# A change to a kernel

A Trainium2 kernel in raw Bass. Each change is traced through the code before it is run; then its result is given, and at the end why.

## The inputs

From the reference program:

~~~python
D_MODEL = 1024
BATCH = 1
SEQ = 256
DEPTH = 1
CHUNK = 64
MEM_LEN = 256
CONV_DIM = D_MODEL
CONV_WIDTH = 3
SB_HEADS = 16
SB_HEAD_DIM = 64
SB_DIM = SB_HEADS * SB_HEAD_DIM
SB_BLOCK = 128
X_HEADS = 4
X_HEAD_DIM = 256
X_DIM = X_HEADS * X_HEAD_DIM
N_BRANCH = 3
D_FF = 4 * D_MODEL
EPS = 1e-6
IN_SPLITS = [CONV_DIM, CONV_DIM, CONV_DIM, SB_DIM, SB_DIM, SB_DIM, X_DIM, N_BRANCH * D_MODEL]
IN_COLS = int(sum(IN_SPLITS))
DEPTH_2 = 2
FOX_HEADS = 8
FOX_HEAD_DIM = 64
FOX_WIDTH = FOX_HEADS * FOX_HEAD_DIM
RET_HEADS = 4
RET_HEAD_DIM = 128
RET_WIDTH = RET_HEADS * RET_HEAD_DIM
MIX_WIDTH = FOX_WIDTH + RET_WIDTH
IN_COLS_2 = 3 * FOX_WIDTH + FOX_HEADS + 4 * RET_WIDTH
D_FF_2 = 4 * D_MODEL
Q_BLOCK = 128
RET_CHUNK = 128
ROPE_BASE = 10000.0
LN_EPS = 1e-5
GN_EPS = 1e-5
DEEPNORM_ALPHA = (2 * DEPTH_2) ** 0.25
DEEPNORM_BETA = (8 * DEPTH_2) ** -0.25
_drawn_inputs = setup_inputs
def setup_inputs(seed=0):
    out = dict(first_inputs(seed))
    for name, value in second_inputs(seed + 1).items():
        if name != "x":
            out[name + "_2"] = value
    return out
def setup_inputs(seed=0):
    import zlib
    import numpy as np
    out = dict(_drawn_inputs(seed))
    spreads = {}
    factors = {'g_mix': 2.689,
     'g_mem': 8.0,
     'q_norm_g': 8.0,
     'k_norm_g': 8.0,
     'g_mlp': 3.034,
     'ret_gn_g_2': 8.0}
    for name, (base, spread) in spreads.items():
        noise = np.random.default_rng([zlib.crc32(name.encode()), seed]).standard_normal(out[name].shape)
        drawn = base * np.exp(spread * noise) if base else spread * noise
        out[name] = __import__('jax').numpy.asarray(drawn.astype(out[name].dtype))
    for name, factor in factors.items():
        out[name] = (out[name] * factor).astype(out[name].dtype)
    return out
~~~

## The kernel

This version passes the check below. Parts that the changes do not touch are left out, as marked.

~~~python
import numpy as np
import concourse.bass as bass
from concourse import mybir
from contextlib import ExitStack
F32 = mybir.dt.float32
F32R = mybir.dt.float32r
ALU = mybir.AluOpType
ACT = mybir.ActivationFunctionType
AX = mybir.AxisListType
P = 128
D = 1024
T = 256
# ... lines 13 to 15 left out
LAYERS = 2
EPS_RMS, EPS_LN, EPS_GN = 1e-6, 1e-5, 1e-5
ALPHA = (2 * LAYERS) ** 0.25
# ... lines 19 to 27 left out
HALVES2 = 50
# ... lines 29 to 34 left out
N_MLP, N_END, N_LN = 0, 1, 2
C_ID, C_PAST, C_KEEP, C_ONE, CONSTS1 = 0, 128, 256, 384, 640
C_COS, C_SIN, C_DECAY, C_CAUSAL, CONSTS2 = 0, 128, 384, 1408, 1792
class Steps:
# ... lines 39 to 43 left out
    def settle(self):
        self.eng.wait_ge(self.sem, self.base + self.n)
def build(nc, mem_t, x_t, x, w1, w2, rows1, rows2, rows3, par1, par2, con1, con2, turns, out):
    with ExitStack() as ctx:
        def sb(name, shape, dt=F32):
            return ctx.enter_context(nc.sbuf_tensor(name, shape, dt))
        def sem(name):
            return ctx.enter_context(nc.semaphore(name))
# ... lines 52 to 88 left out
        X = B2[:, :, :].rearrange("p a t -> p (a t)").rearrange("p (m n) -> p m n", m=2)
# ... lines 90 to 92 left out
        ln_rows = [B[:, :, :].rearrange("p a t -> p (a t)").rearrange("p (r n) -> p r n", r=2)
                   for B in (B3, B1)]
        stats = rs[:, 0, 0:64].rearrange("p (m n) -> p m n", m=2)
# ... lines 96 to 114 left out
        decay = con[:, C_DECAY:C_DECAY + 4 * T].rearrange("p (h n) -> p h n", h=4)
        causal = con[:, C_CAUSAL:C_CAUSAL + 384]
        gate_rows = soft[0:FOX_HEADS, 0, 0:T]
        gate_tmp = soft[0:FOX_HEADS, 1, 0:T]
        decays = rs[:, :, :].rearrange("p a t -> p (a t)")[0:FOX_HEADS, 256:512]
        bias = B6[:, :, :].rearrange("p h (t k) -> p h t k", t=2)
        sb_pt = B7[:, 0:3, :].rearrange("p a t -> p (a t)").rearrange("p (h n) -> p h n", h=2)
        fl = spb[:, 0, :, :]
        fpt = spb[:, 1, :, :]
        gps = ctx.enter_context(nc.psum_tensor("gps", [P, 4, 512], F32))
        aps = ctx.enter_context(nc.psum_tensor("aps", [P, 4, 512], F32))
        raw_loaded = [sem("raw_loaded0"), sem("raw_loaded1")]
        x_piece = [sem(f"x_piece{i}") for i in range(4)]
        w_piece = [sem(f"w_piece{i}") for i in range(8)]
# ... lines 129 to 135 stand in the diff
            hd_sq hd_var hd_log hd_r hd_z hd_tr hd_out up_low
            cx_s cx_max cx_exp cx_p cx_t cx_pt cx_o cx_oe ox_hi ox_lo
            mg mg_tr mg_hi mg_lo ffn_relu ffn_sq ffn_hi hidden
            wf_hi_ready wf_lo_ready f_mm f_top f_gate
            f_sp f_decay f_out f_in0 f_in1 fx_s fx_l fx_max fx_e fx_p fx_t fx_pt fx_o fx_ohi fx_oe
            rt_x rt_tr rt_c rg_sig rg_t rn_s rn_m rn_o gn_v gn_log gn_r gn_n gn_y gn_tr gn_hi gn_lo""".split()
        s = {n: sem(n) for n in names}
        block = ctx.enter_context(nc.Block())
        heads_ends = (MK + 1, MK + 3, XQ + 1, XQ + 3)
        heads = sqh
        hd_sum, hd_v, hd_tmp, hd_r0 = (small[:, i, 8:12] for i in range(4))
        hd_a, hd_r = small[:, 2, 12:16], small[:, 3, 12:16]
        def heads_bank(n, j):
            return aps[:, j if n < 3 else 2 + j, :]
        def acc(m, cp):
            return aps[:, 2 * m + cp, :]
        def wo_acc(m, cp):
            return gps[:, ((1, 2), (3, 0))[m][cp], :]
        def chunk(buf, m, j):
            return buf[:, m, 512 * j:512 * (j + 1)]
# ... lines 156 to 163 left out
        def ahead(n):
            return n % 2 == 0 or n == 2 * LAYERS - 1
        def aheads(n):
            return 2 * sum(ahead(i) for i in range(n))
        def residuals(n):
            return 4 * (N_LN + n) - aheads(n)
# ... lines 170 to 195 left out
        @block.sync
        def _(sp):
# ... lines 198 to 202 left out
            for k in range(KT):
                c = slice(k % 4 * 512, k % 4 * 512 + 512)
                sp.dma_start(raw[:, raw_slot(k // 4), c], w1[k // 4][:, c]).then_inc(w_piece[k], 16)
            sp.dma_start(cst[:, :], con1).then_inc(s["cst_loaded"], 16)
            for k in range(4):
                c = slice(k * 512, k * 512 + 512)
# ... lines 209 to 214 left out
            for k in range(4):
                c = slice(k * 512, k * 512 + 512)
# ... lines 217 to 233 left out
            sp.dma_start(X, x.rearrange("(m p) d -> p m d", p=P)).then_inc(s["x_loaded"], 16)
            def load_main(first, last):
                with sp.Fori(first, last) as i:
# ... lines 237 to 246 left out
            for ly in range(LAYERS):
                h0 = ly * HALVES2 + HALVES1
                def load_pair(i):
                    for a in range(2):
                        load(h0, 2 * i + a, w2[ly * HALVES2 + 2 * i + a])
                def load_rows(i):
                    sp.dma_start(ln_rows[i].rearrange("p r n -> p (r n)"),
# ... lines 254 to 269 left out
                load(h0, LFFN, w2[ly * HALVES2 + LFFN])
                sp.wait_ge(s["rn_o"], 2 * ly + 2)
                load_rows(0)
                load(h0, LFFN + 1, w2[ly * HALVES2 + LFFN + 1])
                sp.wait_ge(s["gn_lo"], 2 * ly + 2)
                load_rows(1)
                if ly + 1 < LAYERS:
                    sp.dma_start(lpar[:, :], par2[ly + 1]).then_inc(s["lpar_loaded"], 16)
                load_pair(10)
                load_pair(11)
                with sp.Fori(12, HALVES2 // 2) as i:
                    for a in range(2):
                        sp.wait_ge(s["lo_ready"], i * 2 + (h0 + a - 1))
                        sp.dma_start(raw[:, a, :], w2[i * 2 + (ly * HALVES2 + a)])\
                          .then_inc(raw_loaded[a], 16)
                if ly + 1 < LAYERS:
# ... lines 286 to 293 stand in the diff
        @block.scalar
        def _(act):
            st = Steps(act, s["act_step"])
            def split(h0, l, start=False):
                act.wait_ge(raw_loaded[raw_slot(l)], raw_count(h0, l))
                if not start:
                    act.wait_ge(s["gemm_done"], h0 + (l - 3))
                act.activation(w_hi[:, ring(l), :], raw[:, raw_slot(l), :], ACT.Copy)\
                   .then_inc(s["hi_ready"], 1)
            def split_gates(n):
                act.wait_ge(s["lpar_loaded"], 16 * (n + 1))
                act.activation(wf_hi, lpar[:, W_F:PARAMS2], ACT.Copy).then_inc(s["wf_hi_ready"], 1)
            def bank(l, ringsize=3):
# ... lines 307 to 309 left out
            def evac(dst, src, done, scale=1.0):
                act.wait_ge(s["gemm_done"], done)
                act.activation(dst, src, ACT.Copy, scale=scale).then_inc(s["evac"], 1)
            def rsqrt_start(v, tmp, r0, done):
                st.mark(act.activation(tmp, v, ACT.Ln))
                st.settle()
                act.activation(r0, tmp, ACT.Exp, scale=-0.5).then_inc(done, 1)
# ... lines 317 to 322 left out
            def rms_hi(i, q, nbuf, hi):
                act.wait_ge(s["nt"], i * 4 + (q + 1))
                act.activation(hi[:, 2 * q:2 * q + 2, :], nbuf[:, 2 * q:2 * q + 2, 0:T], ACT.Copy)\
                   .then_inc(s["nhi"], 1)
            def turn_hi(n, i, hi):
                m, j = i // 2, i % 2
                act.wait_ge(s["t_tr"], 4 * n + i + 1)
                act.activation(operand(hi, m, j), four(turned(m, j)), ACT.Copy)\
                   .then_inc(s["nhi"], 1)
            def root_start(i, m):
                act.wait_ge(s["t_var"], 2 * i + m + 1)
                st.mark(act.activation(stats[:, m, 18:19], stats[:, m, 14:15], ACT.Ln))
                st.settle()
                act.activation(stats[:, m, 15:16], stats[:, m, 18:19], ACT.Exp, scale=-0.5)\
                   .then_inc(s["t_log"], 1)
            def mlp_norm():
                def squared(m, j):
                    act.wait_ge(s["resid"], 2 * m + j + 1)
                    act.activation(dump[:, j, :], chunk(X, m, j), ACT.Square, scale=1.0 / 32,
                                   accum_out=stats[:, m, 20 + j:21 + j]).then_inc(s["t_sq"], 1)
                squared(0, 0)
                squared(0, 1)
                root_start(0, 0)
                turn_hi(N_MLP, 0, R_hi)
                squared(1, 0)
                squared(1, 1)
                root_start(0, 1)
                turn_hi(N_MLP, 1, R_hi)
# ... lines 351 to 359 stand in the diff
                            split(*amid)
                        turn_hi(N_LN + n, 2 * m + 1, hi)
            def up_low(h, l, uu, a):
                act.wait_ge(s["gemm_done"], h + (l + 1))
                act.wait_ge(s["ffn_sq"], uu - 1)
                for nt in range(2):
                    act.activation(staged[:, a, nt * T:(nt + 1) * T], wide_bank(a, nt)[:, T:2 * T], ACT.Copy)\
                       .then_inc(s["up_low"], 1)
            def up(uu, par_, a):
                act.wait_ge(s["ffn_sq"], uu + 1)
                t0 = 4 * par_ + 2 * a
                act.activation(Q_hi[:, t0:t0 + 2, :], two(hid_s[:, a, :]), ACT.Copy)\
                   .then_inc(s["ffn_hi"], 1)
            def up_relu(h0, l0, ub, m):
                act.wait_ge(s["gemm_done"], h0 + (l0 + m + 1))
# ... lines 375 to 377 left out
            def up_hi(n, ub, m):
                act.wait_ge(s["up_tr"], 2 * n + m + 1)
                act.activation(Q_hi[:, 0:4, m * P:(m + 1) * P], four(turned(0, m)), ACT.Copy)\
                   .then_inc(s["ffn_hi"], 1)
            def ffn(h0, l0, n):
# ... lines 383 to 404 left out
                for a in range(2):
                    up_low(h0, l0 + 26 + a, ub + (14 + a), a)
                    if n < LAYERS:
                        split(h0, l0 + 30 + a)
                    up(ub + (14 + a), 1, a)
                    if n == LAYERS:
                        split(h0, l0 + 30 + a)
                if n < LAYERS:
# ... lines 413 to 415 left out
            def sb_out(i):
                act.wait_ge(s["sb_o"], i + 1)
                act.activation(Q_hi[:, i, :], gps[:, 3, 0:T], ACT.Copy).then_inc(s["sb_ohi"], 1)
            def sb_full(i):
# ... lines 420 to 423 left out
                act.activation(b[:, :, 128:256], aps[:, 0:2, 128:256], ACT.Copy).then_inc(s["sb_full"], 1)
            def sb_logs(i):
# ... lines 426 to 430 left out
                st.settle()
                st.mark(act.activation(soft[:, :, :], soft[:, :, :], ACT.Exp, scale=-1.0))
                st.settle()
# ... lines 434 to 438 left out
            def sb_copy(i):
# ... lines 440 to 442 left out
                act.activation(sb_pt, aps[:, 2:4, 0:384], ACT.Copy).then_inc(s["sb_pt"], 1)
# ... lines 444 to 454 left out
            def cx_out(h):
                act.wait_ge(s["cx_o"], h + 1)
                act.activation(ox[:, 2 * h:2 * h + 2, :], two(aps[:, 2, :]), ACT.Copy)\
                   .then_inc(s["cx_oe"], 1)
            def cx_copy(h):
# ... lines 460 to 462 left out
                act.activation(xpt, aps[:, 3, :], ACT.Copy).then_inc(s["cx_pt"], 1)
            def cx_exp(h):
# ... lines 465 to 467 left out
                for t in range(2):
                    act.activation(xp[:, t, :], aps[:, h % 2, t * T:(t + 1) * T], ACT.Exp,
                                   bias=small[:, 1, 2 * h + t:2 * h + t + 1], scale=1.0 / 16,
# ... lines 471 to 475 left out
            def front_piece(k):
                c = slice(k % 4 * 512, k % 4 * 512 + 512)
                if k % 2 == 0:
                    act.wait_ge(x_piece[k // 2], 16)
                act.activation(Q_hi[:, k, :], B6[:, k, :], ACT.Identity, scale=par[:, G_MIX + k:G_MIX + k + 1])\
# ... lines 481 to 484 left out
                act.activation(w_hi[:, k // 4, c], raw[:, k // 4, c], ACT.Copy)\
                   .then_inc(s["hi_ready" if k % 4 == 3 else "front_hi"], 1)
            def values_out(j):
                for m in range(2):
                    act.wait_ge(s["gemm_done"], 2 * j + 2)
                    act.activation(chunk(vs, m, j), gps[:, 2 * j + m, :], ACT.Identity,
                                   scale=small[:, 3, 2 + m:3 + m]).then_inc(s["evac"], 1)
# ... lines 492 to 494 left out
            for k in range(4):
                c = slice(k * 512, k * 512 + 512)
# ... lines 497 to 500 left out
                act.activation(w_hi[:, ring(2), c], raw[:, raw_slot(2), c], ACT.Copy)\
# ... lines 502 to 521 left out
            for h in range(SQK, FFN1):
# ... lines 523 to 529 left out
                elif h < CC:
                    act.wait_ge(s["gemm_done"], h + 1)
                    for nt in range(2):
                        act.activation(qk_tile(h, nt), qk_bank(h, nt)[:, T:2 * T], ACT.Copy,
                                       scale=(0.125, 1.0)[h % 2]).then_inc(s["qk_low"], 1)
# ... lines 535 to 551 left out
                elif h < XQ:
                    if (h - MV) % 2:
                        for m in range(2):
                            evac(chunk(vx, m, (h - MV) // 2), bank(h - 1 + m), h + 1)
                elif h < WO1:
                    if (h - 36) % 4 == 1:
                        for m in range(2):
                            act.wait_ge(s["gemm_done"], h + 1)
# ... lines 560 to 566 left out
                if h in (GATED["conv"] + 4, WO1):
                    for m in range(2):
                        j = int(h == WO1)
                        act.wait_ge(s["mg_tr"], 2 * j + m + 1)
                        act.activation(operand(Q_hi, m, j), four(merged_turned(m, j)), ACT.Copy)\
# ... lines 572 to 602 left out
                if CV0 <= h < CV0 + 4:
                    i = h - CV0
                    act.wait_ge(s["gemm_done"], XQ)
                    act.wait_ge(s["conv_y"], i + 1)
                    act.activation(R_hi[:, 2 * i:2 * i + 2, :], y[:, 2 * i:2 * i + 2, :], ACT.Copy)\
# ... lines 608 to 617 left out
                if h == GATED["x"] - 1:
                    act.wait_ge(s["gemm_done"], h + 1)
                    act.wait_ge(s["cx_oe"], X_HEADS)
                    for i in range(4):
                        act.activation(Q_hi[:, 2 * i:2 * i + 2, :], ox[:, 2 * i:2 * i + 2, :], ACT.Copy)\
# ... lines 623 to 630 left out
            for ly in range(LAYERS):
                h0 = ly * HALVES2 + HALVES1
                p = 2 * ly
                g0 = h0 - p
                def fox_softplus():
                    act.wait_ge(s["f_gate"], ly + 1)
                    st.mark(act.activation(gate_tmp, gate_rows, ACT.Abs))
                    st.settle()
                    st.mark(act.activation(gate_tmp, gate_tmp, ACT.Exp, scale=-1.0))
                    st.settle()
                    act.activation(gate_tmp, gate_tmp, ACT.Ln, bias=one_col[0:FOX_HEADS, :]).then_inc(s["f_sp"], 1)
                def fox_out(c):
                    act.wait_ge(s["fx_o"], ly * 4 + c + 1)
                    act.activation(Q_hi[:, c, :], gps[:, 3, 0:T], ACT.Copy).then_inc(s["fx_ohi"], 1)
                def fox_copy(c):
                    act.wait_ge(s["fx_t"], ly * 4 + c + 1)
                    act.activation(fpt, aps[:, 2:4, 0:384], ACT.Copy).then_inc(s["fx_pt"], 1)
# ... lines 648 to 656 left out
                def rotated_out(r):
                    act.wait_ge(s["rt_tr"], ly * 4 + r + 1)
                    act.activation((rq if r < 2 else rk)[:, :, (r % 2) * P:(r % 2 + 1) * P],
                                   four(rotated(r)), ACT.Copy).then_inc(s["rt_c"], 1)
                for l in range(LWO):
# ... lines 662 to 665 left out
                    elif l in (LFQ, LFQ2):
                        evac(fq[:, 0:2, :] if l == LFQ else fq[:, 2:4, :], two(ps), done, scale=0.125)
# ... lines 668 to 672 left out
                    elif l == LRG + 1:
                        for m in range(2):
                            act.wait_ge(s["gemm_done"], done)
# ... lines 676 to 679 left out
                    if l == LFV + 1:
# ... lines 681 to 683 left out
                        split(g0, p + l + 4)
# ... lines 685 to 695 left out
                    if l <= LRV and l != LFV + 1:
                        split(g0, p + l + 4)
# ... lines 698 to 701 left out
                split(g0, p + LWO + 3)
                for m in range(2):
# ... lines 704 to 706 left out
                    st.settle()
                    act.activation(gs[:, 36:40], gs[:, 52:56], ACT.Exp, scale=-0.5).then_inc(s["gn_log"], 1)
                for m in range(2):
                    gs = gn_stats[:, m, :]
                    act.wait_ge(s["gn_r"], ly * 2 + m + 1)
                    for h in range(RET_HEADS):
                        c = slice(h * P, (h + 1) * P)
                        ins = act.activation(ro[:, m, c], retention_out(m)[:, c], ACT.Identity,
                                             scale=gs[:, 44 + h:45 + h], bias=gs[:, 48 + h:49 + h])
                    ins.then_inc(s["gn_n"], 1)
                split(g0, p + LFFN)
                for m in range(2):
                    act.wait_ge(s["gn_tr"], ly * 2 + m + 1)
                    act.activation(operand(Q_hi, m, 1), four(retention_turned(m)), ACT.Copy)\
                       .then_inc(s["gn_hi"], 1)
                split(g0, p + LFFN + 1)
                layer_norm(ly * 2, R_hi, (g0, p + LFFN + 2))
                ffn(g0, p + LFFN, ly + 1)
                if ly + 1 < LAYERS:
                    layer_norm(ly * 2 + 1, H_hi, (g0, p + HALVES2 + LFQ))
# ... lines 727 to 732 stand in the diff
            def split(h0, l):
                dve.wait_ge(s["hi_ready"], h0 + (l + 1))
                dve.tensor_tensor(w_lo[:, ring(l), :], raw[:, raw_slot(l), :],
                                  w_hi[:, ring(l), :].bitcast(F32), ALU.subtract)\
                   .then_inc(s["lo_ready"], 1)
            def split_gates(n):
                dve.wait_ge(s["wf_hi_ready"], n + 1)
                dve.tensor_tensor(wf_lo, lpar[:, W_F:PARAMS2], wf_hi.bitcast(F32), ALU.subtract)\
                   .then_inc(s["wf_lo_ready"], 1)
            def two(ap):
                return ap.rearrange("p (a t) -> p a t", a=2)
            def newton(v, r0, a, r, done):
                st.mark(dve.scalar_tensor_tensor(a, v, -0.5, r0, ALU.mult, ALU.mult))
                st.settle()
                st.mark(dve.tensor_tensor(a, a, r0, ALU.mult))
                st.settle()
                ins = dve.scalar_tensor_tensor(r, a, 1.5, r0, ALU.add, ALU.mult)
                if done is None:
                    st.mark(ins)
                    st.settle()
                else:
                    ins.then_inc(done, 1)
            def square_sums(squared):
                dve.wait_ge(s["nsq"], squared)
                st.mark(dve.tensor_tensor(B5[:, 0:4, :], B5[:, 0:4, :], B5[:, 4:8, :], ALU.add))
                st.settle()
                dve.tensor_tensor(B5[:, 0:2, :], B5[:, 0:2, :], B5[:, 2:4, :], ALU.add)\
# ... lines 760 to 764 left out
            def rms_var(i):
                dve.wait_ge(s["nsum"], i + 1)
                dve.tensor_scalar(rs[:, 2, :], aps[:, 3, 0:T], 1.0 / D, EPS_RMS, ALU.mult, ALU.add)\
                   .then_inc(s["nvar"], 1)
                dve.wait_ge(s["nvar"], i + 1)
            def rms_tile(q, src, nbuf, g):
                for k in (2 * q, 2 * q + 1):
                    ins = dve.scalar_tensor_tensor(nbuf[:, k, 0:T], src[:, k, :], g[:, k:k + 1],
                                                   rs[:, 2, :], ALU.mult, ALU.mult)
                ins.then_inc(s["nt"], 1)
            def rms_lo(i, q, nbuf, hi, lo):
                dve.wait_ge(s["nhi"], i * 4 + (q + 1))
                dve.tensor_tensor(lo[:, 2 * q:2 * q + 2, :], nbuf[:, 2 * q:2 * q + 2, 0:T],
                                  hi[:, 2 * q:2 * q + 2, :].bitcast(F32), ALU.subtract)\
# ... lines 779 to 781 left out
            def root(i, m):
                v, r0, a, r = (stats[:, m, c:c + 1] for c in (14, 15, 16, 17))
                dve.wait_ge(s["t_log"], 2 * i + m + 1)
                newton(v, r0, a, r, None)
            def turn_lo(n, i, hi, lo):
                m, j = i // 2, i % 2
                dve.wait_ge(s["nhi"], 4 * (n + 2) + i + 1)
                dve.tensor_tensor(operand(lo, m, j), four(turned(m, j)),
                                  operand(hi, m, j).bitcast(F32), ALU.subtract)\
                   .then_inc(s["nlo"], 1)
            def residual(m, j, out, scale):
                t = chunk(X, m, j)
                if scale is None:
                    ins = dve.tensor_tensor(t, t, out, ALU.add)
                else:
                    ins = dve.scalar_tensor_tensor(t, t, scale, out, ALU.mult, ALU.add)
                ins.then_inc(s["resid"], 1)
            def sum_done(n, m, j, last):
                if m == 0:
                    dve.wait_ge(s["acc_ready"], 2 * n + j + 1)
                else:
                    dve.wait_ge(s["gemm_done"], last - 1 + j)
            def mlp_norm(last):
                def added(m, j):
                    sum_done(N_MLP, m, j, last)
                    residual(m, j, acc(m, j), None)
                def rooted(m):
                    dve.wait_ge(s["t_sq"], 2 * m + 2)
                    st.settle()
                    dve.tensor_scalar(stats[:, m, 14:15], stats[:, m, 20:21], stats[:, m, 21:22],
                                      EPS_RMS, ALU.add, ALU.add).then_inc(s["t_var"], 1)
                    dve.wait_ge(s["t_var"], m + 1)
                    root(0, m)
                def scaled_chunk(m, j):
                    dve.scalar_tensor_tensor(chunk(scaled, m, j), chunk(X, m, j), stats[:, m, 17:18],
                                             g_mlp[:, 512 * j:512 * (j + 1)], ALU.mult, ALU.mult)\
                       .then_inc(s["t_z"], 1)
# ... lines 819 to 834 left out
            def residual_ahead(n, out, products):
                dve.wait_ge(s["gemm_done"], products)
                for j in range(2):
                    dve.scalar_tensor_tensor(out(1, j), chunk(X, 1, j), ALPHA, out(1, j), ALU.mult, ALU.add)\
                       .then_inc(s["summed"], 1)
            def layer_norm(n, out, hi, lo, last, amid=None):
                i = N_LN + n
                g_row, b_row = ln_rows[n % 2][:, 0, :], ln_rows[n % 2][:, 1, :]
                def summed(m, j):
                    return out(m, j) if m and ahead(n) else chunk(X, m, j)
                def added(m, j):
                    sum_done(i, m, j, last)
                    if not (m and ahead(n)):
                        residual(m, j, out(m, j), ALPHA)
                        dve.wait_ge(s["resid"], residuals(n) + 2 * m + j + 1)
                    st.mark(dve.bn_stats(stats[:, m, 6 * j:6 * j + 6], summed(m, j)))
                def centred(m, j):
                    t = chunk(X, m, j)
                    st.mark(dve.scalar_tensor_tensor(t, summed(m, j), stats[:, m, 12:13],
                                                     g_row[:, 512 * j:512 * (j + 1)],
                                                     ALU.subtract, ALU.mult))
                def finished(m, j):
# ... lines 857 to 868 stand in the diff
                    finished(m, 0)
                    if m and hi is not None:
                        turn_lo(i, 1, hi, lo)
                    centred(m, 1)
                    st.settle()
                    finished(m, 1)
                dve.wait_ge(s["rows_loaded"], 16 * (n + 2))
                added(0, 0)
                added(0, 1)
                rooted(0)
# ... lines 879 to 884 stand in the diff
                    turn_lo(i, 2, hi, lo)
                    split(*amid)
                    turn_lo(i, 3, hi, lo)
            def up(n, uu, a):
                for nt in range(2):
                    t = staged[:, a, nt * T:(nt + 1) * T]
                    dve.wait_ge(s["up_low"], 2 * uu + (nt - 3 - 4 * n))
                    ins = dve.tensor_tensor(t, t, wide_bank(a, nt)[:, 0:T], ALU.add)
                ins.then_inc(s["ffn_relu"], 1)
                dve.wait_ge(s["ffn_relu"], uu + 1)
                dve.scalar_tensor_tensor(hid_s[:, a, :], staged[:, a, :], 0.0, staged[:, a, :], ALU.max, ALU.mult)\
                   .then_inc(s["ffn_sq"], 1)
            def up_lo_part(uu, par_, a):
                t0 = 4 * par_ + 2 * a
                dve.wait_ge(s["ffn_hi"], uu + 1)
                dve.tensor_tensor(Q_lo[:, t0:t0 + 2, :], two(hid_s[:, a, :]),
                                  Q_hi[:, t0:t0 + 2, :].bitcast(F32), ALU.subtract)\
                   .then_inc(s["hidden"], 1)
            def up_square(ub, m):
                dve.wait_ge(s["ffn_relu"], ub + m + 1)
                dve.tensor_tensor(hid_s[:, m, :], staged[:, m, :], staged[:, m, :], ALU.mult)\
                   .then_inc(s["ffn_sq"], 1)
            def up_lo(ub, m):
                dve.wait_ge(s["ffn_hi"], ub + m + 1)
                t = Q_lo[:, 0:4, m * P:(m + 1) * P]
                dve.tensor_tensor(t, four(turned(0, m)),
                                  Q_hi[:, 0:4, m * P:(m + 1) * P].bitcast(F32), ALU.subtract)\
                   .then_inc(s["hidden"], 1)
            def ffn(h0, l0, n):
# ... lines 914 to 935 left out
                for a in range(2):
                    up(n, ub + (14 + a), a)
                    if n < LAYERS:
                        split(h0, l0 + 30 + a)
                    up_lo_part(ub + (14 + a), 1, a)
                    if n == LAYERS:
                        split(h0, l0 + 30 + a)
                if n == LAYERS:
                    residual_ahead(2 * n - 1, acc, h0 + (l0 + 26))
                if n < LAYERS:
# ... lines 946 to 948 left out
            def sb_out(i):
                dve.wait_ge(s["sb_ohi"], i + 1)
                dve.tensor_tensor(Q_lo[:, i, :], gps[:, 3, 0:T], Q_hi[:, i, :].bitcast(F32),
                                  ALU.subtract).then_inc(s["sb_olo"], 1)
            def sb_masked(i):
# ... lines 954 to 958 left out
                dve.tensor_tensor(b[:, :, 0:3:2, :], z[:, :, 0:3:2, :],
                                  past.unsqueeze(1).unsqueeze(1).to_broadcast([P, 2, 2, P]), ALU.add)\
                   .then_inc(s["sb_past"], 1)
            def sb_arg(i):
                b = spb[:, i % 2, :, :]
                dve.wait_ge(s["sb_sp"], i + 1)
                dve.scalar_tensor_tensor(soft[:, :, :], b, 0.0, soft[:, :, :], ALU.max, ALU.add)\
                   .then_inc(s["sb_sum"], 1)
                dve.wait_ge(s["sb_sum"], i + 1)
                for hh in range(2):
                    ins = dve.tensor_tensor_scan(soft[:, hh, ::-1], keep[:, ::-1], soft[:, hh, ::-1], 0.0,
                                                 ALU.mult, ALU.add)
                ins.then_inc(s["sb_suffix"], 1)
                dve.wait_ge(s["sb_suffix"], i + 1)
                dve.tensor_tensor(b, b, soft[:, :, :], ALU.subtract).then_inc(s["sb_arg"], 1)
            def head_var(n):
                dve.wait_ge(s["hd_sq"], n + 1)
                dve.tensor_scalar(hd_v, hd_sum, 1.0 / 256, EPS_RMS, ALU.mult, ALU.add).then_inc(s["hd_var"], 1)
            def head_scale(n):
# ... lines 978 to 981 left out
                for m in range(2):
                    for a in range(2):
                        c = 2 * m + a
                        t = heads[:, m, a * T:(a + 1) * T]
                        ins = dve.tensor_scalar(t, t, hd_r[:, c:c + 1], None, ALU.mult)
                ins.then_inc(s["hd_z"], 1)
            def head_gain(n):
# ... lines 989 to 992 left out
                for j in range(2):
                    dve.tensor_scalar(dst[:, 2 * p:2 * p + 2, j, :], two(heads_bank(n, j)),
                                      par[:, g + j:g + j + 1], None, ALU.mult).then_inc(s["hd_out"], 1)
            def cx_max(h):
                dve.wait_ge(s["cx_s"], h + 1)
                st.mark(dve.tensor_reduce(small[:, 0, 2 * h:2 * h + 2], two(aps[:, h % 2, :]),
                                          AX.X, ALU.max))
                st.settle()
                dve.tensor_scalar(small[:, 1, 2 * h:2 * h + 2], small[:, 0, 2 * h:2 * h + 2],
                                  -1.0 / 16, None, ALU.mult).then_inc(s["cx_max"], 1)
            def cx_scale(h):
                dve.wait_ge(s["cx_exp"], 2 * h + 2)
                st.mark(dve.reciprocal(small[:, 3, 2 * h:2 * h + 2], small[:, 2, 2 * h:2 * h + 2]))
                st.settle()
                for t in range(2):
                    ins = dve.tensor_scalar(xp[:, t, :], xp[:, t, :],
                                            small[:, 3, 2 * h + t:2 * h + t + 1], None, ALU.mult)
                ins.then_inc(s["cx_p"], 1)
            def front_piece(k):
                c = slice(k % 4 * 512, k % 4 * 512 + 512)
                dve.wait_ge(s["front_g"], k + 1)
                dve.scalar_tensor_tensor(Q_lo[:, k, :], B6[:, k, :], par[:, G_MIX + k:G_MIX + k + 1],
                                         Q_hi[:, k, :].bitcast(F32), ALU.mult, ALU.subtract)\
# ... lines 1016 to 1020 left out
                dve.tensor_tensor(w_lo[:, k // 4, c], raw[:, k // 4, c], w_hi[:, k // 4, c].bitcast(F32),
                                  ALU.subtract).then_inc(s["lo_ready" if k % 4 == 3 else "front_lo"], 1)
# ... lines 1023 to 1027 left out
            for k in range(4):
                c = slice(k * 512, k * 512 + 512)
# ... lines 1030 to 1033 left out
                dve.tensor_tensor(w_lo[:, ring(2), c], raw[:, raw_slot(2), c], w_hi[:, ring(2), c].bitcast(F32),
                                  ALU.subtract).then_inc(s["lo_ready" if k == 3 else "front_lo"], 1)
# ... lines 1036 to 1039 left out
            dve.tensor_scalar(small[:, 0, 0:2], aps[:, 2, 0:2], 1.0 / D, EPS_RMS, ALU.mult, ALU.add)\
# ... lines 1041 to 1045 left out
            def scaled_half(i):
                dst, factor = ((qs, 0.125), (ks, 1.0))[i]
                h = SQK + i
                dve.wait_ge(s["gemm_done"], h + 1)
                dve.scalar_tensor_tensor(dst[:, 0:2, :], two(gps[:, h % 3, :]), factor, rows(2, 2),
                                         ALU.mult, ALU.mult).then_inc(s["qk_scaled"], 1)
# ... lines 1052 to 1069 left out
            for h in range(SQK, FFN1):
                def scores_sum():
                    for nt in range(2):
                        dve.wait_ge(s["qk_low"], 2 * (h - SQK - 2) + nt + 1)
                        dve.scalar_tensor_tensor(qk_tile(h, nt), qk_bank(h, nt)[:, 0:T], (0.125, 1.0)[h % 2],
                                                 qk_tile(h, nt), ALU.mult, ALU.add).then_inc(s["qk_wide"], 1)
# ... lines 1076 to 1090 left out
                if CH <= h < MK:
# ... lines 1092 to 1095 left out
                    if h < CB:
                        t = u[:, 2 * i:2 * i + 2, 2:T + 2]
                        dve.wait_ge(s["pads"], 1)
                        dve.tensor_tensor(t, t, sg, ALU.mult).then_inc(s["staged_free"], 1)
                        dve.wait_ge(s["staged_free"], staged_n)
                        for tap in (2, 1, 0):
                            for k in (2 * i, 2 * i + 1):
                                wc = par[:, CONVW + 8 * tap + k:CONVW + 8 * tap + k + 1]
                                if tap == 2:
                                    ins = dve.tensor_scalar(y[:, k, :], u[:, k, 2:T + 2], wc, None, ALU.mult)
                                else:
                                    ins = dve.scalar_tensor_tensor(y[:, k, :], u[:, k, tap:T + tap], wc,
                                                                   y[:, k, :], ALU.mult, ALU.add)
                            st.mark(ins)
                            st.settle()
                    else:
                        t = y[:, 2 * i:2 * i + 2, :]
                        dve.tensor_tensor(t, t, sg, ALU.mult).then_inc(s["staged_free"], 1)
                elif 36 <= h < WO1 and (h - 36) % 4 == 3:
                    for m in range(2):
                        dve.wait_ge(s["evac"], h + m)
                        t = chunk(merged, m, (h - 36) // 4 % 2)
                        sg, gg = staged[:, m, :], gate[:, m, :]
                        staged_n += 1
                        if h < GATED["x"]:
                            dve.tensor_tensor(t, sg, gg, ALU.mult).then_inc(s["staged_free"], 1)
                        else:
                            st.mark(dve.tensor_tensor(sg, sg, gg, ALU.mult))
                            st.settle()
                            dve.tensor_tensor(t, t, sg, ALU.add).then_inc(s["staged_free"], 1)
# ... lines 1126 to 1128 left out
                if h in (GATED["conv"] + 4, WO1):
                    for m in range(2):
                        j = int(h == WO1)
                        dve.wait_ge(s["mg_hi"], 2 * j + m + 1)
                        dve.tensor_tensor(operand(Q_lo, m, j), four(merged_turned(m, j)),
                                          operand(Q_hi, m, j).bitcast(F32), ALU.subtract)\
# ... lines 1135 to 1151 left out
                if CV0 <= h < CV0 + 4:
# ... lines 1153 to 1157 left out
                    dve.tensor_tensor(R_lo[:, 2 * i:2 * i + 2, :], y[:, 2 * i:2 * i + 2, :],
                                      R_hi[:, 2 * i:2 * i + 2, :].bitcast(F32), ALU.subtract)\
# ... lines 1160 to 1164 left out
                if h == GATED["x"] - 1:
                    for i in range(4):
                        dve.wait_ge(s["ox_hi"], i + 1)
                        dve.tensor_tensor(Q_lo[:, 2 * i:2 * i + 2, :], ox[:, 2 * i:2 * i + 2, :],
                                          Q_hi[:, 2 * i:2 * i + 2, :].bitcast(F32), ALU.subtract)\
# ... lines 1170 to 1177 left out
            def ended(m, j):
                sum_done(N_END, m, j, HALVES1)
                residual(m, j, acc(m, j), None)
# ... lines 1181 to 1190 left out
            for ly in range(LAYERS):
                h0 = ly * HALVES2 + HALVES1
                p = 2 * ly
                g0 = h0 - p
                e0 = ly * EVACS2 + EVACS1
                def gate_sum():
                    dve.wait_ge(s["f_top"], ly + 1)
                    dve.tensor_tensor(gate_rows, gps[PARAMS2 - W_F:GATE_ROWS, 3, 0:T], gate_rows, ALU.add)\
                       .then_inc(s["f_gate"], 1)
                def fox_decays():
                    dve.wait_ge(s["f_sp"], ly + 1)
                    st.mark(dve.scalar_tensor_tensor(gate_tmp, gate_rows, 0.0, gate_tmp, ALU.min, ALU.subtract))
                    st.settle()
                    dve.tensor_tensor_scan(decays, one_col[0:FOX_HEADS, :].to_broadcast([FOX_HEADS, T]),
                                           gate_tmp, 0.0, ALU.mult, ALU.subtract).then_inc(s["f_decay"], 1)
                def fox_max(c):
# ... lines 1207 to 1211 left out
                    heads = slice(2 * c, 2 * c + 2)
                    scores = aps[:, 0:2, 0:384].rearrange("p h (t k) -> p h t k", t=3)
                    masked = fl.rearrange("p h (t k) -> p h t k", t=3)
                    st.mark(dve.tensor_tensor(masked[:, :, 0:2, :], scores[:, :, 0:2, :],
                                              bias[:, heads, 0:1, :].to_broadcast([P, 2, 2, P]), ALU.add))
                    st.mark(dve.tensor_tensor(masked[:, :, 2, :], scores[:, :, 2, :], bias[:, heads, 1, :], ALU.add))
                    st.settle()
                    diagonal = masked[:, :, 0:3:2, :]
                    block_mask = causal[:, 0:P].unsqueeze(1).unsqueeze(1).to_broadcast([P, 2, 2, P])
                    dve.tensor_tensor(diagonal, diagonal, block_mask, ALU.add).then_inc(s["fx_l"], 1)
                    dve.wait_ge(s["fx_l"], ly * 4 + c + 1)
                    top = small[:, 3, 4 * c:4 * c + 4]
                    dve.tensor_reduce(top[:, 0:3:2], fl[:, :, 0:128], AX.X, ALU.max)
                    st.mark(dve.tensor_reduce(top[:, 1:4:2], fl[:, :, 128:384], AX.X, ALU.max))
                    st.settle()
                    dve.tensor_scalar(small[:, 1, 4 * c:4 * c + 4], top, -1.0, None, ALU.mult)\
                       .then_inc(s["fx_max"], 1)
                def fox_scale(c):
# ... lines 1230 to 1232 left out
                    st.settle()
                    first, second = blocks(r)
                    dve.tensor_tensor(fl[:, :, 0:128], fl[:, :, 0:128], first.to_broadcast([P, 2, P]), ALU.mult)
                    dve.tensor_tensor(fl[:, :, 128:384], fl[:, :, 128:384], second.to_broadcast([P, 2, T]),
                                      ALU.mult).then_inc(s["fx_p"], 1)
                def fox_out(c):
                    dve.wait_ge(s["fx_ohi"], ly * 4 + (c + 1))
                    dve.tensor_tensor(Q_lo[:, c, :], gps[:, 3, 0:T], Q_hi[:, c, :].bitcast(F32),
                                      ALU.subtract).then_inc(s["fx_oe"], 1)
                def rotate(u):
# ... lines 1243 to 1246 left out
                    for d in range(2):
                        st.mark(dve.tensor_tensor(rott[:, :, d, :], x[:, :, 1 - d, :],
                                                  sin_b[:, u % 2, d, :].unsqueeze(1).to_broadcast([P, 4, 64]), ALU.mult))
                    st.settle()
                    st.mark(dve.tensor_tensor(x, x, cos_b[:, u % 2, :].unsqueeze(1).unsqueeze(1)
                                              .to_broadcast([P, 4, 2, 64]), ALU.mult))
                    st.settle()
                    dve.tensor_tensor(x, x, rott, ALU.add).then_inc(s["rt_x"], 1)
                def retention_mask(h):
                    sc = (aps[:, 0, :], aps[:, 1, :], gps[:, 1, :], gps[:, 3, :])[h]
                    dve.wait_ge(s["rn_s"], ly * 4 + h + 1)
                    dve.tensor_tensor(inner[:, h, 0:256], sc[:, 0:256], decay[:, h, :], ALU.mult)
                    ins = dve.tensor_tensor(inner[:, h, 256:384], sc[:, 256:384], decay[:, h, 0:128], ALU.mult)
                    if h % 2:
                        ins.then_inc(s["rn_m"], 1)
                def gated(m):
                    dve.wait_ge(s["rg_sig"], ly * 2 + m + 1)
                    dve.tensor_tensor(rg[:, m, :], gps[:, (LRG + 2 + m) % 3, :], rsig[:, m, :], ALU.mult)\
                       .then_inc(s["rg_t"], 1)
                def scaled_gate(m):
                    dve.wait_ge(s["rg_t"], ly * 2 + m + 1)
                    st.mark(dve.tensor_tensor(rg[:, m, :], rg[:, m, :], gn_row, ALU.mult))
                for l in range(LWO):
                    if l == LFV + 1:
                        gate_sum()
                        split(g0, p + l + 4)
# ... lines 1273 to 1277 left out
                    if l == 5:
                        split(g0, p + l + 3)
# ... lines 1280 to 1291 left out
                    if l <= LRV and l not in (LFV + 1, 4):
                        split(g0, p + l + 4)
# ... lines 1294 to 1297 left out
                def gn_moments(m):
# ... lines 1299 to 1308 left out
                    dve.tensor_scalar(gs[:, 32:36], gs[:, 25:32:2], EPS_GN, None, ALU.add).then_inc(s["gn_v"], 1)
# ... lines 1310 to 1316 left out
                def gn_gated(m):
                    dve.wait_ge(s["gn_n"], ly * 2 + m + 1)
                    dve.tensor_tensor(ro[:, m, :], ro[:, m, :], rg[:, m, :], ALU.mult).then_inc(s["gn_y"], 1)
                def gn_lo(m):
                    dve.wait_ge(s["gn_hi"], ly * 2 + m + 1)
                    dve.tensor_tensor(operand(Q_lo, m, 1), four(retention_turned(m)),
                                      operand(Q_hi, m, 1).bitcast(F32), ALU.subtract).then_inc(s["gn_lo"], 1)
# ... lines 1324 to 1343 left out
        def _(pe):
# ... lines 1345 to 1364 left out
            def rows_first(h0, l, bank_, op_hi, op_lo, split_count=None):
# ... lines 1366 to 1371 left out
                ins.then_inc(s["gemm_done"], 1)
# ... lines 1373 to 1382 left out
            def rows_wide(h0, l, a):
# ... lines 1384 to 1389 left out
                ins.then_inc(s["gemm_done"], 1)
            def scores_wide(h):
# ... lines 1392 to 1405 left out
                ins.then_inc(s["gemm_done"], 1)
# ... lines 1407 to 1427 left out
            def tokens_half(h0, l, g, banks, op_hi, op_lo, second_free=None, freed="evac"):
# ... lines 1429 to 1432 left out
                tokens_part(l, gps[:, banks[1], :], 1, g, op_hi, op_lo, start=(g == 0), stop=(g == 1))\
                    .then_inc(s["gemm_done"], 1)
            def turn(n, i, src, ready, count):
# ... lines 1436 to 1440 left out
                ins.then_inc(s["t_tr"], 1)
# ... lines 1442 to 1447 left out
            def tokens_after_norm(h0, l, n, banks, op_hi, op_lo, src, ready, count):
                for m in range(2):
                    for g in range(2):
# ... lines 1451 to 1456 left out
                        if m == 1:
                            ins.then_inc(s["gemm_done"], 1)
# ... lines 1459 to 1463 left out
            def ffn(h0, l0, n, src, ready, count, after):
# ... lines 1465 to 1469 left out
                def down(h, l, par_, uu, first=False, pause=False):
                    pe.wait_ge(s["hidden"], uu)
                    for a in range(2):
# ... lines 1473 to 1476 left out
                        ins.then_inc(s["gemm_done"], 1)
                def last_down(l, par_, uu):
                    pe.wait_ge(s["hidden"], uu)
                    for m in range(2):
                        for a in range(2):
# ... lines 1482 to 1484 left out
                            ins.then_inc(s["acc_ready" if m == 0 else "gemm_done"], 1)
# ... lines 1486 to 1508 left out
                for m in range(2):
                    if m:
                        pe.wait_ge(s["summed"], aheads(2 * n - 1) + 2)
                    for par_ in range(2):
                        pe.wait_ge(s["hidden"], ub + 14 + 2 * par_)
                        for a in range(2):
# ... lines 1515 to 1518 left out
                            if m:
                                ins.then_inc(s["gemm_done"], 1)
# ... lines 1521 to 1597 left out
            def front_half(g):
# ... lines 1599 to 1617 left out
                ins.then_inc(s["gemm_done"], 1)
# ... lines 1619 to 1642 left out
            third_half(1).then_inc(s["gemm_done"], 1)
# ... lines 1644 to 1650 left out
            for h in range(3, FFN1):
# ... lines 1652 to 1694 left out
                elif h < WO1 + 2:
                    pe.wait_ge(s["lo_ready"], h + 1)
                    for m in range(2):
                        ins = tokens_part(h, acc(m, h - WO1), m, 0, Q_hi, Q_lo, start=True,
                                          hi_ready=(s["mg_lo"], m + 1))
                        if m == 1:
                            ins.then_inc(s["gemm_done"], 1)
                        if h == WO1:
                            turn_merged(1, m)
                elif h == WO1 + 2:
                    for m in range(2):
                        for a in range(2):
# ... lines 1707 to 1710 left out
                            ins.then_inc(s["acc_ready" if m == 0 else "gemm_done"], 1)
# ... lines 1712 to 1739 left out
            for ly in range(LAYERS):
# ... lines 1741 to 1743 left out
                g0 = h0 - p
# ... lines 1745 to 1798 left out
                def w_out():
# ... lines 1800 to 1813 left out
                    tokens_part(p + LWO, wo_acc(1, 0), 1, 0, Q_hi, Q_lo, start=True, stop=True)\
                        .then_inc(s["gemm_done"], 1)
# ... lines 1816 to 1818 left out
                    tokens_part(p + LWO + 1, wo_acc(1, 1), 1, 0, Q_hi, Q_lo, start=True, stop=True)\
                        .then_inc(s["gemm_done"], 1)
                    turn_retention(1)
                    for m in range(2):
                        if m:
                            pe.wait_ge(s["summed"], aheads(2 * ly) + 2)
                        for a in range(2):
# ... lines 1826 to 1831 left out
                            ins.then_inc(s["acc_ready" if m == 0 else "gemm_done"], 1)
# ... lines 1833 to 1890 left out
def shape_constants():
# ... lines 1892 to 1909 left out
    block = np.where(i[None, :] <= i[:, None], 0.0, -3.0e38)
# ... lines 1911 to 1913 left out
def kernel(**inputs):
# ... lines 1915 to 1935 left out
    g0, g1, g2 = (win[:, i * D:(i + 1) * D] for i in (7, 8, 9))
# ... lines 1937 to 1943 left out
    for ly in range(LAYERS):
# ... lines 1945 to 1959 left out
        for ly in range(LAYERS)])
# ... lines 1961 to 1974 left out
~~~

## The check

Each version is built for the chip and then run in the instruction-level simulator with its race detector on. The run must end, and the outputs must be finite and agree with the reference within bounds. A version can fail by a data race, a semaphore race, a deadlock, NaN or inf, wrong values, a read of memory that it has not written, or a refusal by the build. The simulator fills memory that was never written with NaN and refuses most reads of bytes that still belong to an earlier tile.

## Change 1, to the kernel above

~~~diff
--- before.py
+++ after.py
@@ -129,7 +129,7 @@
         names = """qk_low qk_wide zeros front_xlo qk_scaled front_g front_hi front_lo vs_var vs_log vs_scale mem_loaded x_loaded par_loaded cst_loaded con_loaded lpar_loaded out_stored
             hi_ready lo_ready gemm_done evac act_step dve_step pads
             nsq nsum nvar nlog nrow nt nhi nlo resid acc_ready sqsum rows_loaded gn_row_loaded
-            t_sq t_var t_log t_z t_tr summed
+            t_sq t_var t_log t_z t_tr summed t_weighted t_mean t_centred
             up_tr
             staged_free conv_y cv_hi cv_lo
             sb_z sb_past sb_full sb_sp sb_sum sb_suffix sb_arg sb_e sb_t sb_pt sb_o sb_ohi sb_olo
@@ -286,8 +286,9 @@
                     for a in range(2):
                         load(h0 + HALVES2, LFV + a, w2[(ly + 1) * HALVES2 + a])
             for m in range(2):
-                for j in range(2):
-                    sp.wait_ge(s["t_z"], 4 * (N_LN + 2 * LAYERS - 2) + 2 * m + j + 1)
+                for i in range(2):
+                    j = (i, 1 - i)[m]
+                    sp.wait_ge(s["t_z"], 4 * (N_LN + 2 * LAYERS - 2) + 2 * m + i + 1)
                     sp.dma_start(out[m * P:(m + 1) * P, 512 * j:512 * (j + 1)], chunk(X, m, j))\
                       .then_inc(s["out_stored"], 16)
             sp.wait_ge(s["out_stored"], 64)
@@ -351,9 +352,14 @@
                 split(0, FFN1 + 2)
                 turn_hi(N_MLP, 2, R_hi)
                 turn_hi(N_MLP, 3, R_hi)
+            def weighted_mean(n):
+                g0 = ln_rows[n % 2][:, 0, 0:512]
+                act.activation(g0, g0, ACT.Copy, scale=stats[:, 1, 12:13]).then_inc(s["t_mean"], 1)
             def layer_norm(n, hi, amid=None):
                 for m in range(2):
                     root_start(1 + n, m)
+                    if m and hi is None:
+                        weighted_mean(n)
                     if hi is not None:
                         turn_hi(N_LN + n, 2 * m, hi)
                         if m == 0:
@@ -727,6 +733,14 @@
                     split(g0, p + HALVES2 + LFK)
                 else:
                     layer_norm(ly * 2 + 1, None)
+        @block.gpsimd
+        def _(pool):
+            mean = ln_rows[(2 * LAYERS - 1) % 2][:, 0, 0:512]
+            pool.wait_ge(s["t_weighted"], 1)
+            pool.wait_ge(s["t_mean"], 1)
+            for c in (slice(0, 256), slice(256, 512)):
+                t = chunk(X, 1, 0)[:, c]
+                pool.tensor_tensor(t, t, mean[:, c], ALU.subtract).then_inc(s["t_centred"], 1)
         @block.vector
         def _(dve):
             st = Steps(dve, s["dve_step"])
@@ -857,12 +871,25 @@
                     t = chunk(X, m, j)
                     dve.scalar_tensor_tensor(t, t, stats[:, m, 17:18], b_row[:, 512 * j:512 * (j + 1)],
                                              ALU.mult, ALU.add).then_inc(s["t_z"], 1)
+                def finished_last():
+                    for c in (slice(0, 256), slice(256, 512)):
+                        t = chunk(X, 1, 0)[:, c]
+                        dve.wait_ge(s["t_centred"], 1 + c.start // 256)
+                        ins = dve.scalar_tensor_tensor(t, t, stats[:, 1, 17:18], b_row[:, c], ALU.mult, ALU.add)
+                    ins.then_inc(s["t_z"], 1)
                 def rooted(m):
                     st.settle()
                     st.mark(dve.bn_aggr(stats[:, m, 12:14], stats[:, m, 0:12]))
                     st.settle()
                     dve.tensor_scalar(stats[:, m, 14:15], stats[:, m, 13:14], EPS_LN, None, ALU.add)\
                        .then_inc(s["t_var"], 1)
+                    if m and hi is None:
+                        centred(1, 1)
+                        dve.wait_ge(s["t_var"], 2 * (1 + n) + 2)
+                        root(1 + n, 1)
+                        finished(1, 1)
+                        finished_last()
+                        return
                     centred(m, 0)
                     dve.wait_ge(s["t_var"], 2 * (1 + n) + m + 1)
                     root(1 + n, m)
@@ -879,6 +906,9 @@
                 added(1, 0)
                 if hi is not None:
                     turn_lo(i, 0, hi, lo)
+                else:
+                    dve.tensor_tensor(chunk(X, 1, 0), summed(1, 0), g_row[:, 0:512], ALU.mult)\
+                       .then_inc(s["t_weighted"], 1)
                 added(1, 1)
                 rooted(1)
                 if hi is not None:
~~~

### Trace

1. The diff by hunk.
   - Names: three new semaphores, `t_weighted t_mean t_centred`.
   - Sync: the four output stores now go (0,0), (0,1), (1,1), (1,0), with `t_z` thresholds counted by `i`.
   - Scalar: `weighted_mean(n)` rewrites `ln_rows[n % 2][:, 0, 0:512]` in place, called for m = 1 when `hi is None`.
   - Gpsimd: a new block subtracts that row from `chunk(X, 1, 0)` in two 256-column pieces.
   - Vector: `finished_last`, an early-return path in `rooted(1)`, and a `tensor_tensor` after `added(1, 0)` that writes `chunk(X, 1, 0)`.

2. Algebra and row index. Old chunk (1,0): `(x - mean) * g`, then `* r + b`. New: DVE writes x·g, ACT writes g·mean, Pool forms x·g − g·mean, and DVE applies r and b. These are equal apart from rounding. LAYERS is 2, so the last norm is n = 2·1+1 = 3. `ln_rows[n % 2]` and Pool's `ln_rows[(2 * LAYERS - 1) % 2]` both give index 1, the B1 view. The row slice is 0:512 and the pieces are 0:256 and 256:512; `b_row[:, c]` takes the same columns. Finite and correct.

3. The early write of X(1,0). `ahead(3)` is true through `n == 2 * LAYERS - 1`, so `summed(1, 0)` is `acc(1, 0)` = `aps[:, 2, :]`. Does anything still need the old X(1,0)? `residual_ahead` read `chunk(X, 1, j)` and put ALPHA·X into the PSUM bank; it is earlier on DVE. Its `summed` increments release the later m = 1 accumulation (`pe.wait_ge(s["summed"], aheads(2 * n - 1) + 2)`), and `sum_done(1, 0)` waits `gemm_done >= last - 1` for that accumulation. So those reads finished before the new write. Transposes of norm 2 were consumed through `t_tr`, `nhi` and `turn_lo` before the feed-forward. The old value is dead.

4. PSUM access of the new op. It reads bank 2 of aps while PE may be working on bank 3 for `acc(1, 1)`. The Trainium skill's PSUM page makes collision a matter of the same bank and quadrant, so different banks are safe. The preceding `bn_stats` reads bank 2 on the same engine. Operands: one PSUM input, one SBUF input, SBUF output. The PSUM page forbids only two tensor inputs from PSUM. Legal.

5. ACT overwrites g while DVE may be reading it? Readers of `g_row[:, 0:512]` for n = 3 are `centred(0, 0)` and the new weighted product. `centred(1, 0)` is gone from this path, and `centred(1, 1)` reads 512:1024. ACT reaches `weighted_mean` after `root_start(4, 1)`, which waits `t_var >= 2*4+1+1 = 10`. On DVE the order is weighted product, `bn_stats` of (1,1) marked, `st.settle()`, `bn_aggr`, `st.settle()`, then the `tensor_scalar` that raises `t_var` to 10. The product has no mark of its own, but the marked `bn_stats` follows it in a queue that the PSUM page calls strict FIFO, and the vector page has the next op start after the pipe empties. The settled mark thus lies after the product's reads. The `t_var` wait closes this write-after-read.

6. Is the mean ready for ACT? `scale=stats[:, 1, 12:13]` is written by `bn_aggr(stats[:, m, 12:14], ...)`, whose mark is settled before the `t_var` increment. Nothing rewrites column 12 afterwards. ACT's `Exp` writes column 15 and DVE's Newton writes 16 and 17, so there is no overlap. The g row's load was awaited by DVE through `rows_loaded >= 16*(n+2)` before the chain that leads to `t_var`.

7. Legality of the ACT instruction. Other printed per-partition scales use `ACT.Identity`; this one uses `ACT.Copy`. Would that be refused? The activation-table page says scale and bias may be immediates or per-partition SBUF pointers whichever table is read, and mentions special operand handling for Copy without naming a restriction on scale. Here bias keeps its default and the scale is [P,1] fp32. A refusal is not supported, though a little doubt remains. In-place elementwise with equal input and output is no overlap hazard.

8. Pool. Waits are `t_weighted >= 1` and `t_mean >= 1`; each has one incrementer and fires once, since the printed ACT code passes `None` only for the last norm. The matching DVE call is left out; its `hi` is taken to be None at the same n. Both inputs and the output are SBUF fp32 starting at partition 0, so no PSUM operand reaches Pool. The product is complete at `t_weighted`, the mean row at `t_mean`. Pool's second piece touches columns disjoint from the first, so cores running apart across the two instructions share nothing.
   Another gpsimd block in omitted lines cannot be seen; the printed text shows none.

9. `t_centred`: can the second instruction's increment satisfy the wait for 1? Each core takes instruction 2 only after its share of instruction 1, and each completes once all eight cores are done. The counts therefore arrive in order: 1 means columns 0:256 landed, 2 means 256:512. `dve.wait_ge(s["t_centred"], 1 + c.start // 256)` gives 1 then 2, matching.

10. New DVE path. `centred(1, 1)` marks and writes X(1,1) from aps bank 3 with settled mean. The `t_var` wait is 2·4+2 = 10. `root(4, 1)` waits `t_log >= 10`, given by ACT's Exp, then `newton(..., None)` ends in mark and settle. That settle also covers `centred(1, 1)` and column 17, so `finished(1, 1)` reads landed data. `finished_last` reads column 17 likewise, and X(1,0) after Pool. One mark fewer is emitted, but `Steps` counts its own marks.

11. Hang? DVE raises `t_var` before waiting for `t_log`; ACT raises `t_log`, then `t_mean` with no further wait; Pool then needs only earlier events; DVE waits on Pool last. There is no cycle.

12. Stores. Base is 4·(2+4−2) = 16. m = 0: i = 0,1, j = 0,1, thresholds 17 and 18. m = 1: i = 0 gives j = 1 at 19, i = 1 gives j = 0 at 20. DVE's `t_z` order is finished(0,0), finished(0,1), finished(1,1), then the second piece of `finished_last`: 17, 18, 19, 20. The first piece precedes the incrementing one in the FIFO, so 20 covers both. Four stores still give 64 for `out_stored`.

13. Shared ports: DVE and Pool may block each other over the shared SBUF pair, which costs time only. All new DVE tensor inputs from SBUF start at partition 0, so the cross-quadrant hang warning does not apply. Three more semaphores have no visible conflict; the printed names are below the 256 on the core, of which some are reserved.

14. Weighing. No fault was followed to a failure. The riskiest new access is ACT's in-place overwrite of the g row that DVE has just read, closed by `act.wait_ge(s["t_var"], 2 * i + m + 1)` after DVE's settle. The remaining doubts are the Copy with a pointer scale and unseen lines. The forecast is that the version passes.

Verdict before the run: it passes the check (chance of passing: 89 in 100).

### Result

The version passed the check.

## Why change 1 passed

A near version failed with a data race:

~~~text
PsumBankConflict: PSUM bank conflict (core 0): Activation READ(aps) and the earlier DVE READ(aps) both use PSUM bank 7, partitions 0-31, and nothing orders them: the earlier instruction is DVE instruction #960 and engine Activation is only synchronized with DVE instructions through #951.
Prior Instruction I-3625 : DVE BNStats wait:S[gemm_done]>=196 out=[dt.float32@rs_set+38:[[768, 128], [1, 6]]] in=[dt.float32@aps_set+1536:[[2048, 128], [1, 512]]]  update:S[dve_step]++1
[cut]
~~~

From that version to this one (the hunks that bear on the fault; 5 others are left out):

~~~diff
--- before.py
+++ after.py
@@ -352,12 +353,12 @@
                 turn_hi(N_MLP, 2, R_hi)
                 turn_hi(N_MLP, 3, R_hi)
-            def last_copied(products):
-                act.wait_ge(s["gemm_done"], products)
-                act.activation(chunk(X, 1, 1), acc(1, 1), ACT.Copy).then_inc(s["t_copied"], 1)
-            def layer_norm(n, hi, amid=None, last=None):
+            def weighted_mean(n):
+                g0 = ln_rows[n % 2][:, 0, 0:512]
+                act.activation(g0, g0, ACT.Copy, scale=stats[:, 1, 12:13]).then_inc(s["t_mean"], 1)
+            def layer_norm(n, hi, amid=None):
                 for m in range(2):
+                    root_start(1 + n, m)
                     if m and hi is None:
-                        last_copied(last)
-                    root_start(1 + n, m)
+                        weighted_mean(n)
                     if hi is not None:
                         turn_hi(N_LN + n, 2 * m, hi)
@@ -878,4 +884,11 @@
                     dve.tensor_scalar(stats[:, m, 14:15], stats[:, m, 13:14], EPS_LN, None, ALU.add)\
                        .then_inc(s["t_var"], 1)
+                    if m and hi is None:
+                        centred(1, 1)
+                        dve.wait_ge(s["t_var"], 2 * (1 + n) + 2)
+                        root(1 + n, 1)
+                        finished(1, 1)
+                        finished_last()
+                        return
                     centred(m, 0)
                     dve.wait_ge(s["t_var"], 2 * (1 + n) + m + 1)
@@ -897,4 +907,7 @@
                 if hi is not None:
                     turn_lo(i, 0, hi, lo)
+                else:
+                    dve.tensor_tensor(chunk(X, 1, 0), summed(1, 0), g_row[:, 0:512], ALU.mult)\
+                       .then_inc(s["t_weighted"], 1)
                 added(1, 1)
                 rooted(1)
~~~

This change could most easily have broken where ACT rewrites the g row in place while DVE still uses it. DVE reads `g_row[:, 0:512]` in the `t_weighted` product. The `bn_stats` of `added(1, 1)` follows on the same queue, then `st.settle()`, `bn_aggr`, and the `tensor_scalar` that raises `t_var` to 10. ACT's `root_start` waits for 2·4+1+1 = 10 before `weighted_mean`, so those reads are over and the mean is written. Pool waits for `t_weighted` and `t_mean`; DVE waits for `t_centred` 1 and 2 before using each half.

The near version gave ACT `last_copied`, a copy out of `acc(1, 1)`, which is `aps[:, 3, :]`, after only `gemm_done`. DVE's `bn_stats` of the same chunk waits for the same product (`gemm_done` >= 196) and reads the same bank. The message names this pair: an Activation read of `aps` and the earlier `BNStats` read at offset 1536, both in bank 7. The PSUM page gives the rule: two engines may not use one bank and quadrant at once, reads against reads included.

Here ACT's added work, `weighted_mean`, touches only SBUF. The product that hands Pool its data is read from PSUM by DVE itself.

On a chip. No chip run of this version is shown, and a pass in the simulator leaves that open.

The trace in hindsight. The forecast was right. Steps 4 and 5 decided it: step 4 tests the bank rule on the new PSUM read, and step 5 closes the g-row overwrite through `t_var` 10. No conclusion is found false, but one premise of step 5 is too strong: the vector page adds that a next op that is not held starts before the pipe empties. The in-order queue still puts the product's reads ahead of those of the marked `bn_stats`. The recounts hold: `t_var` 2·4+2 = 10, store base 4·(2+4−2) = 16 with thresholds 17 to 20, and four stores of 16 for 64. The pass settles for the builder and simulator the doubt in step 7 about `ACT.Copy` with a per-partition scale, and step 8's doubt about another gpsimd block. Step 8 rested on the left-out DVE `layer_norm` call, taken to have `hi` None. The trace did not say that ACT's added work avoids PSUM altogether, the point the near version turns on.

To carry over. When part of a chain moves to another engine, check whether the new instruction reads a PSUM bank that the old engine still reads, since a shared producer semaphore does not order the two readers. When an operand row is overwritten in place, find the wait that follows its last read.
